# A change to a kernel

A Trainium2 kernel in raw Bass. Each change is traced through the code before it is run; then its result is given, and at the end why.

## The inputs

From the reference program:

~~~python
D_MODEL = 1024
BATCH = 1
SEQ = 256
DEPTH = 1
RET_HEADS = 4
RET_DK = 128
RET_DV = 256
RET_CHUNK = 128
ROPE_BASE = 10000.0
ATT_PATTERNS = ((128, 1), (512, 4), (2048, 16))
ATT_GROUPS = 3
ATT_HEADS_PER_GROUP = 4
ATT_HEADS = ATT_GROUPS * ATT_HEADS_PER_GROUP
ATT_DH = 128
ATT_QBLOCK = 128
REL_BUCKETS = 32
REL_MAX_EXACT = REL_BUCKETS // 2
REL_MAX_DIST = 2048
N_EXPERTS = 32
TOP_K = 4
D_EXPERT = D_MODEL
SWIGLU_LIMIT = 7.0
SWIGLU_ALPHA = 1.702
MOE_BLOCK = 128
EPS = 1e-6
GN_EPS = 1e-5
RET_QK_W = RET_HEADS * RET_DK
RET_V_W = RET_HEADS * RET_DV
ATT_W = ATT_HEADS * ATT_DH
ATT_OUT_W = ATT_HEADS_PER_GROUP * ATT_DH
IN_SPLITS = (RET_QK_W, RET_QK_W, RET_V_W, RET_V_W, ATT_W, ATT_W, ATT_W, D_MODEL, D_MODEL)
IN_W = 9728
DEPTH_2 = 2
N_MIXERS = 2
HEAD_DIM = 64
N_MIX_HEADS = 12
W_MIX = N_MIX_HEADS * HEAD_DIM
N_MEM_HEADS = 4
W_MEM = N_MEM_HEADS * HEAD_DIM
N_MEM = 256
GMLP_CHUNK = 128
MOBA_BLOCK = 256
MOBA_TOPK = 3
MOBA_Q_BLOCK = 64
LN_EPS = 1e-5
def setup_inputs(seed=0):
    out = dict(first_inputs(seed))
    for name, value in second_inputs(seed + 1).items():
        if name != "x":
            out[name + "_2"] = value
    return out
def setup_inputs(seed=0):
    import zlib
    import numpy as np
    out = dict(_drawn_inputs(seed))
    spreads = {}
    factors = {'g_mix': 4.208,
     'rel_bias': 5.609,
     'g_ffn': 3.565,
     'b_router': 5.51,
     'b_mlp1': 8.0,
     'b_mlp2': 45.157,
     'g_final': 2.715,
     'a_ln_v_g_2': 89.906,
     'a_ln_v_b_2': 91.574,
     'a_b_s_2': 8.948,
     'mem_2': 2.758,
     'w_mem_kv_2': 2.694}
    for name, (base, spread) in spreads.items():
        noise = np.random.default_rng([zlib.crc32(name.encode()), seed]).standard_normal(out[name].shape)
        drawn = base * np.exp(spread * noise) if base else spread * noise
        out[name] = __import__('jax').numpy.asarray(drawn.astype(out[name].dtype))
    for name, factor in factors.items():
        out[name] = (out[name] * factor).astype(out[name].dtype)
    return out
~~~

## The kernel

This version passes the check below. Parts that the changes do not touch are left out, as marked.

~~~python
import math
from contextlib import ExitStack
import numpy as np
import concourse.bass as bass
from concourse import mybir
FP32 = mybir.dt.float32
F32R = mybir.dt.float32r
I32 = mybir.dt.int32
ALU = mybir.AluOpType
ACT = mybir.ActivationFunctionType
AX = mybir.AxisListType
P = 128
S = 256
# ... lines 14 to 92 left out
        self.name, self.by, self.slots, self.units = name, by, slots, units
# ... lines 94 to 101 left out
        self.slots, self.units, self.released, self.raw_released = [], [], {}, {}
# ... lines 103 to 113 left out
        for part in range(parts):
# ... lines 115 to 135 left out
        job.bank, job.before = bank, self.last_in.get(bank)
# ... lines 137 to 230 left out
        self.full, self.part, self.taken = sem("full"), sem("part_done"), sem("slot_taken")
# ... lines 232 to 238 left out
    def wait_freed(self, eng, name):
        job = self.jobs.by_name[name]
        eng.wait_ge(self.freed[job.by], job.freed)
# ... lines 242 to 268 left out
        q, part, chunks, n = self.jobs.units[u]
# ... lines 270 to 290 left out
        units = jobs[0].units
# ... lines 292 to 371 left out
def mixer(nc, M, A, scratch):
    x_sb, bank, small = M["x"], M["bank"], M["small"]
# ... lines 374 to 463 left out
    units = [(h, t) for h in range(RH) for t in range(T)]
# ... lines 465 to 486 left out
    for u in range(len(units) + 1):
# ... lines 488 to 501 left out
        if u:
            jobs.add(f"ao{u - 1}", "dve", high=True)
# ... lines 504 to 516 left out
    with ctx:
# ... lines 518 to 532 left out
        def high_places(job, b, parts=None):
            parts = xh if parts is None else parts
            name = job.name
            if name.startswith("ao"):
# ... lines 537 to 674 left out
        def _(dve):
# ... lines 676 to 689 left out
            def divide(u):
                w = P * (units[u][1] + 1)
                wait_freed(dve, f"sb{u}")
                step(nc.vector.tensor_tensor(rsum[:, u % 2:u % 2 + 1], lsum[:, u % 2, 0:1], lsum[:, u % 2, 1:2], ALU.add))
                step(nc.vector.reciprocal(rsum[:, u % 2:u % 2 + 1], rsum[:, u % 2:u % 2 + 1]))
                pr = probs[:, u % 2, :, 0:w]
                nc.vector.tensor_scalar(pr, pr, rsum[:, u % 2:u % 2 + 1], None, ALU.mult).then_inc(probs_ready, 1)
# ... lines 697 to 721 left out
            for what, job in jobs.sequence():
                if what == "split":
# ... lines 724 to 727 left out
                    if job in divided_at:
                        divide(divided_at[job])
# ... lines 730 to 735 left out
                if job.hi:
# ... lines 737 to 740 left out
                    if name[:2] == "ao" and int(name[2:]) + 1 < len(units) and int(name[2:]) + 1 not in divided_at.values():
                        divide(int(name[2:]) + 1)
# ... lines 743 to 872 left out
        def _(pe):
# ... lines 874 to 881 left out
            for job in jobs.list:
# ... lines 883 to 1006 left out
                elif name.startswith("ao"):
# ... lines 1008 to 1053 left out
    x_sb, psum, bank, small = M["x"], M["psum"], M["bank"], M["small"]
# ... lines 1055 to 1083 left out
    ident, ones, before = const(M, "ident"), const(M, "ones"), const(M, "before")
# ... lines 1085 to 1113 left out
        def wait_freed(eng, name):
            job = jobs.by_name[name]
            eng.wait_ge(freed[job.by], job.freed)
# ... lines 1117 to 1496 left out
def layer(nc, M, A, i, out=None):
    x_sb, bank, small = M["x"], M["bank"], M["small"]
    ctx = ExitStack()
    RING_LAYER = 4
    QK = W_MIX // P
    CAT, HID, MEM = KC, KC, 2 * KC
    arena = M["shared"]
    high = ctx.enter_context(nc.sbuf_tensor(f"layer{i}_w_hi", [P, BUFFERS, UNIT], F32R))
    low = ctx.enter_context(nc.sbuf_tensor(f"layer{i}_w_lo", [P, BUFFERS, UNIT], F32R))
    both = ctx.enter_context(nc.sbuf_tensor(f"layer{i}_x_parts", [P, HID + FC2, 2, S], F32R))
    xh, xl = both[:, :, 0, :], both[:, :, 1, :]
    rows = free(M["base"], 0, 4, D)
    kmT, vm = free(M["kv"], 1024 * i, 2, N_MEM), free(M["kv"], 1024 * i + 512, 2, W_MEM)
    u_nat, wsT, v_nat, v_rows = free(arena, 0, T, W_MIX), free(arena, 1536, HEADS, P), free(arena, 3072, T, W_MIX), free(arena, 4608, 2, W_MIX)
    mem_nat = free(M["base"], 0, T, D)
    qT, kT, v_self = free(arena, 0, QK, S), free(arena, 1536, QK, S), free(arena, 3072, T, W_MIX)
    silu, hid, gated = free(arena, 0, 2, N), free(arena, 1024, 2, N), free(arena, 2048, 2, N)
    probs = free(arena, 6144, 2, 4, S)
    ws = free(arena, 6144, HEADS, P)
    probsT = free(arena, 8192, 2, 4, P)
    g_fin = final_gain(M)
    sums = M["psum"][:, 0:T * D].rearrange("p (t d) -> p t d", t=T)
    qmT = free(arena, 9216, 2, S)
    stats, mv, root = free(small, 0, T, 3, 6), free(small, 36, T, 2), small[:, 40:42]
    bsT, negmax, lsum = small[:, 44:56], free(small, 56, 2, 4), free(small, 64, 2, 4)
    sumsq, rstd = small[:, 72:74], small[:, 74:76]
    bs = M["b12"][:, 0:P]
    ident, upto, causal = const(M, "ident"), const(M, "upto"), const(M, "causal")
    jobs = Jobs(range(BANKS))
    w_kv, w_in = A["w_mem_kv_2"], A["b_w_in_2" if i else "a_w_in_2"][0]
    units = [("mem", 0, t) for t in range(T)]
    if i:
        units += [("self", c, t) for c in range(3) for t in range(T)]
    def scores(u):
        by = "act" if units[u][0] == "mem" else "dve"
        jobs.add(f"sa{u}", by)
        jobs.add(f"sb{u}", by)
    def weights_over(u):
        kind, c, t = units[u]
        for n in range(2 if kind == "mem" else t + 1):
            jobs.add(f"pT{u}:{n}", "act")
    def transposes(name):
        for t in range(T):
            for half in range(2):
                jobs.add(f"{name}{t}{half}", "dve", high=True)
    if i == 0:
        jobs.banks, jobs.first = list(range(BANKS // 2, BANKS)), 1
        transposes("xT")
        jobs.banks, jobs.turn = list(range(BANKS)), 0
        jobs.pair("vn0", "act", jobs.rows(w_in, W_MIX))
        transposes("memT")
        jobs.pair("vn1", "act", jobs.rows(w_in, W_MIX + N, W_MIX - N))
        jobs.add("km0", "act", jobs.wide(w_kv[0], 0))
        for n in range(3):
            jobs.add(f"wsT{n}", "dve")
        jobs.add("bsT", "dve")
        jobs.pair("un0", "act", jobs.rows(w_in, 0))
        jobs.pair("un1", "act", jobs.rows(w_in, N, W_MIX - N))
        jobs.add("qm", "act", jobs.wide(w_in, 2 * W_MIX))
        scores(0)
        scores(1)
        for n in range(3):
            jobs.add(f"sv{n}", "dve")
        jobs.pair("vm0", "act", jobs.rows(w_kv[0], W_MEM, W_MEM))
        weights_over(0)
        for n in range(3):
            jobs.add(f"mixT{n}", "dve", high=True)
        jobs.add("ao0", "dve", high=True)
        weights_over(1)
        jobs.add("ao1", "dve", high=True)
    else:
        transposes("xT")
        jobs.add("qm", "act", jobs.wide(w_in, 3 * W_MIX))
        fill = [(f"{what}{n}", at + WIDE * n) for n in range(3) for what, at in (("q_", 0), ("k_", W_MIX), ("v_", 2 * W_MIX))]
        def some():
            if fill:
                name, col = fill.pop(0)
                if name[0] == "v":
                    jobs.pair(name, "act", jobs.rows(w_in, col, WIDE))
                else:
                    jobs.add(name, "act", jobs.wide(w_in, col))
        some()
        for u in range(len(units) + 1):
            if u:
# ... lines 1581 to 1589 stand in the diff
                jobs.hold_last.add(next(job.name for job in reversed(jobs.list) if job.units and job.name[-2:] != "t1"))
        assert not fill
    for half in range(2):
        jobs.pair(f"pr{half}", "dve", jobs.rows(A["w_mix_out_2"][i], N * half), apart=half == 1, ahead=1 if i else 3)
    if i == 0:
        jobs.add("km1", "act", jobs.wide(w_kv[1], 0))
        transposes("yT")
        jobs.pair("vm1", "act", jobs.rows(w_kv[1], W_MEM, W_MEM))
    else:
        transposes("yT")
    w_ffn = A["w_ffn_in_2"][i]
    for n in range(F2 // WIDE):
        jobs.add(f"fg{n}", "dve", jobs.wide(w_ffn, WIDE * n), twin=True)
        jobs.add(f"fu{n}", "dve", jobs.wide(w_ffn, F2 + WIDE * n), twin=True)
    for half in range(2):
        jobs.pair(f"fo{half}", "dve", jobs.rows(A["w_ffn_out_2"][i], N * half), apart=half == 1)
    with ctx:
        def sem(name):
            return ctx.enter_context(nc.semaphore(f"layer{i}_{name}"))
        def only_first(name):
            return sem(name) if i == 0 else None
        slots = [(M["ahead"], 0), (M["ahead"], SLOT), (M["shared"], 9728), (M["kept"], 0)]
        stream = Stream(nc, sem, jobs, slots, RING_LAYER, high, low, M["ahead_here"][i])
        full, freed_by_act, freed_by_dve, wait_freed = stream.full, stream.freed["act"], stream.freed["dve"], stream.wait_freed
        xh_ready, hid_high, hid_low = sem("xh_ready"), sem("hid_high"), sem("hid_low")
        silu_ready, hid_ready, half_ready = sem("silu_ready"), sem("hid_ready"), sem("half_ready")
        squares_ready, mean_ready, fin_root_ready, fin_ready = only_first("squares_ready"), only_first("mean_ready"), only_first("fin_root_ready"), only_first("fin_ready")
        rows_here, mem_here, ws_here, v_rows_here, bs_here = sem("rows_here"), M["mem_here"], sem("ws_here"), sem("v_rows_here"), sem("bs_here")
        step_sem, var_ready, root_ready, v_ready = sem("dve_step"), sem("var_ready"), sem("root_ready"), sem("v_ready")
        squares = free(arena, 6144, T, D)
        max_ready, exp_ready, probs_ready, x_ready, out_done = sem("max_ready"), sem("exp_ready"), sem("probs_ready"), sem("x_ready"), sem("out_done")
        block = ctx.enter_context(nc.Block())
        def two_banks(job):
            return M["psum"][:, N * job.bank:N * job.bank + 2 * N].rearrange("p (a h s) -> p a h s", a=2, h=2)
        def two_parts(job, b, parts):
            name = job.name
            if name.startswith("ao"):
                kind, c, t = units[int(name[2:])]
                at = CAT + (QK if kind == "mem" else 2 * c)
                return parts[:, at:at + 2, P * t:P * t + P], b[:, 0:2 * P].rearrange("p (a s) -> p a s", a=2)
            if name.startswith("mixT"):
                at = CAT + 2 * int(name[4])
                return parts[:, at:at + 2, :], b.rearrange("p (a s) -> p a s", a=2)
            t, half = int(name[-2]), int(name[-1])
            at = 4 * half + (MEM if name[0] == "m" else 0)
            return parts[:, at:at + 4, P * t:P * t + P], b.rearrange("p (k s) -> p k s", k=4)
        @block.sync
        def _(sp):
            if i == 0:
                sp.dma_start(bs, A["a_b_s_2"][0]).then_inc(bs_here, 16)
            for q in range(stream.loaded, len(jobs.slots)):
                stream.load(sp, q)
            if out is None:
                for n, src in enumerate(first_slots(A, i + 1)):
                    old = max(q for q in range(len(jobs.slots)) if q % RING_LAYER == n)
                    sp.wait_ge(stream.lo_ready, jobs.slots[old][2][-1] + 1)
                    load_ahead(sp, M, i + 1, n, src)
            else:
                for t in range(T):
                    sp.wait_ge(x_ready, 2 * (T + t + 1))
                    sp.dma_start(out[0, P * t:P * t + P, :], x_sb[:, t, :]).then_inc(out_done, 16)
                sp.wait_ge(out_done, 16 * T)
        @block.gpsimd
        def _(pool):
            if i == 0:
                for n, name in enumerate(("a_ln_v_g_2", "a_ln_v_b_2")):
                    pool.dma_start(v_rows[:, n, :].unsqueeze(1), A[name][0:1, :].partition_broadcast(P)).then_inc(v_rows_here, 16)
                pool.wait_ge(squares_ready, T)
                pool.dma_start(ws, A["a_w_s_2"][0].rearrange("g t s -> t g s")).then_inc(ws_here, 16)
                pool.wait_ge(fin_ready, T)
                pool.wait_ge(full, jobs.full("memT11"))
            for n, name in enumerate(("ln_mix_g_2", "ln_mix_b_2", "ln_ffn_g_2", "ln_ffn_b_2")):
                pool.dma_start(rows[:, n, :].unsqueeze(1), A[name][i:i + 1, :].partition_broadcast(P)).then_inc(rows_here, 16)
            pool.wait_ge(rows_here, 64)
        @block.scalar
        def _(act):
            roots = [0]
            def take_root(t):
                roots[0] += 1
                act.wait_ge(var_ready, roots[0])
# ... lines 1670 to 1740 left out
                elif name.startswith("km"):
                    last = nc.scalar.copy(free(M["kv"], 1024 * int(name[2]), 2, N_MEM), pair)
                elif name.startswith("vm"):
                    last = nc.scalar.copy(free(M["kv"], 1024 * int(name[2]) + 512, 2, W_MEM)[:, int(name[4]), :], b[:, 0:W_MEM])
                elif name.startswith("q_"):
                    n = int(name[2])
                    last = nc.scalar.mul(qT[:, 2 * n:2 * n + 2, :], pair, DH ** -0.5)
                elif name.startswith("k_"):
                    n = int(name[2])
                    last = nc.scalar.copy(kT[:, 2 * n:2 * n + 2, :], pair)
                elif name.startswith("v_"):
                    n, t = int(name[2]), int(name[4])
                    last = nc.scalar.copy(v_self[:, t, WIDE * n:WIDE * n + WIDE], b[:, 0:WIDE])
                elif name.startswith("pT"):
                    n = int(name.split(":")[1])
                    last = nc.scalar.copy(probsT[:, n], b.rearrange("p (h s) -> p h s", h=4))
                last.then_inc(freed_by_act, 1)
        @block.vector
        def _(dve):
            step = Chain(dve, step_sem)
            roots = [0]
            def final_norm():
                dve.wait_ge(squares_ready, T)
                nc.vector.tensor_scalar(rstd, sumsq, 1.0 / D, EPS, ALU.mult, ALU.add).then_inc(mean_ready, 1)
                dve.wait_ge(fin_root_ready, 1)
                step(nc.vector.reciprocal(rstd, rstd))
                dve.wait_ge(M["fin_here"], 16)
                for t in range(T):
                    nc.vector.scalar_tensor_tensor(x_sb[:, t, :], sums[:, t, :], rstd[:, t:t + 1], g_fin, ALU.mult, ALU.mult).then_inc(fin_ready, 1)
            def norm(t, pieces, v, g, b, ready):
                step(nc.vector.bn_aggr(mv[:, t, :], stats[:, t, 0:pieces, :]))
                nc.vector.tensor_scalar(mv[:, t, 1:2], mv[:, t, 1:2], LN_EPS, None, ALU.add).then_inc(var_ready, 1)
                step.mark(nc.vector.scalar_tensor_tensor(v, v, mv[:, t, 0:1], g, ALU.subtract, ALU.mult))
                roots[0] += 1
                dve.wait_ge(root_ready, roots[0])
                step(nc.vector.reciprocal(root[:, t:t + 1], root[:, t:t + 1]))
                w = v.shape[1] // 2
                for half in range(2):
                    cols = slice(w * half, w * half + w)
                    nc.vector.scalar_tensor_tensor(v[:, cols], v[:, cols], root[:, t:t + 1], b[:, cols], ALU.mult, ALU.add).then_inc(ready, 1)
            def divide(u):
                kind, c, t = units[u]
                w = S if kind == "mem" else P * (t + 1)
                if kind == "mem":
                    wait_freed(dve, f"sb{u}")
                else:
                    dve.wait_ge(exp_ready, 2 * (u - T) + 2)
                step(nc.vector.reciprocal(lsum[:, u % 2, :], lsum[:, u % 2, :]))
                pr = probs[:, u % 2, :, 0:w]
                nc.vector.tensor_tensor(pr, pr, lsum[:, u % 2, :].unsqueeze(2).to_broadcast([P, 4, w]), ALU.mult).then_inc(probs_ready, 1)
            twins = [0]
            def halves_of(job, dst):
                twins[0] += 1
                dve.wait_ge(half_ready, twins[0])
                dst = dst.rearrange("p (a s) -> p a s", a=2)
                nc.vector.tensor_tensor(dst, dst, two_banks(job)[:, :, 0, :], ALU.add).then_inc(freed_by_dve, 1)
            def hidden_low(n):
                dve.wait_ge(hid_ready, n + 1)
                dve.wait_ge(hid_high, n + 1)
                places = (slice(None), slice(HID + 2 * n, HID + 2 * n + 2), slice(None))
                nc.vector.tensor_tensor(xl[places], hid[:, n % 2, :].rearrange("p (a s) -> p a s", a=2), xh[places].bitcast(FP32), ALU.subtract).then_inc(hid_low, 1)
            for what, job in jobs.sequence("sb"):
                if what == "split":
                    if job or i:
                        stream.split_low(dve, job)
                    continue
                name, b = job.name, bank[job.bank]
                pair = b.rearrange("p (a s) -> p a s", a=2)
                if name == "xT00" and i == 0:
                    final_norm()
                    stream.split_low(dve, 0)
                if name == "km0":
                    step.sync()
                    dve.wait_ge(v_rows_here, 32)
                    for tile in range(T):
                        norm(tile, 2, v_nat[:, tile, :], v_rows[:, 0, :], v_rows[:, 1, :], v_ready)
                if name == "pr0t0":
                    dve.wait_ge(rows_here, 64)
                if job.hi:
                    dve.wait_ge(full, job.index + 1)
# ... lines 1821 to 1828 stand in the diff
                    wait_freed(dve, name)
                    step.mark(nc.vector.bn_stats(stats[:, t, n, :], v_nat[:, t, N * n:min(N * n + N, W_MIX)]))
                    continue
                if name[:2] in ("sa", "sb"):
                    u, part = int(name[2:]), "ab".index(name[1])
                    kind, c, t = units[u]
                    dve.wait_ge(full, job.index + 1)
                    src = pair
                    if kind == "self":
                        w = P * (t + 1)
                        src = probs[:, u % 2, 2 * part:2 * part + 2, 0:w]
                        mask = causal[:, S - w:S].unsqueeze(1).to_broadcast([P, 2, w])
# ... lines 1841 to 1848 stand in the diff
                if name.startswith("fg"):
                    n = int(name[2:])
                    halves_of(job, gated[:, n % 2, :])
                    continue
                dve.wait_ge(full, job.index + 1)
                if name.startswith("wsT"):
                    n = int(name[3])
                    nc.vector.tensor_tensor(wsT[:, 4 * n:4 * n + 4, :], b.rearrange("p (g s) -> p g s", g=4), upto.unsqueeze(1).to_broadcast([P, 4, P]), ALU.mult).then_inc(freed_by_dve, 1)
                elif name == "bsT":
                    nc.vector.tensor_copy(bsT, b[:, 0:HEADS]).then_inc(freed_by_dve, 1)
                elif name.startswith("sv"):
                    n = int(name[2])
                    wait_freed(dve, "bsT")
                    wait_freed(dve, "un1t1")
                    for j in range(4):
                        g = 4 * n + j
                        cols = u_nat[:, :, DH * g:DH * g + DH]
                        last = nc.vector.scalar_tensor_tensor(cols, b.rearrange("p (g c d) -> p g c d", g=4, c=T)[:, j], bsT[:, g:g + 1], cols, ALU.add, ALU.mult)
                    last.then_inc(freed_by_dve, 1)
                    if n != 1:
                        divide(n // 2)
                elif name[:2] in ("pr", "fo"):
                    half, t = int(name[2]), int(name[4])
                    cols = x_sb[:, t, N * half:N * half + N]
                    nc.vector.scalar_tensor_tensor(cols, cols, ALPHA, b, ALU.mult, ALU.add).then_inc(freed_by_dve, 1)
                    dve.wait_ge(freed_by_dve, job.freed)
                    step.mark(nc.vector.bn_stats(stats[:, t, half, :], cols))
                    if half:
                        step.sync()
                        r = 0 if name[0] == "p" else 2
                        norm(t, 2, x_sb[:, t, :], rows[:, r, :], rows[:, r + 1, :], x_ready)
                elif name.startswith("fu"):
                    n = int(name[2:])
                    halves_of(job, hid[:, n % 2, :])
                    wait_freed(dve, name)
                    dve.wait_ge(silu_ready, n + 1)
                    nc.vector.tensor_tensor(hid[:, n % 2, :], silu[:, n % 2, :], hid[:, n % 2, :], ALU.mult).then_inc(hid_ready, 1)
                    if n:
                        hidden_low(n - 1)
                    if n == F2 // WIDE - 1:
                        hidden_low(n)
        @block.tensor
        def _(pe):
            def pair_of(job, at, ready=None, part=slice(None)):
                other = jobs.by_name[job.name[:-1] + "1"]
                if not part.start:
                    stream.start(pe, other)
                stream.natural(pe, (job, other), [bank[j.bank][:, 0:jobs.slots[j.slots[0]][1].shape[2]] for j in (job, other)], xh[:, at:, :], xl[:, at:, :], ready, part)
            early = f"pT{len(units) - 1}:0" if i else "ao1"
            begun = slice(0, 2)
            short = {"qm": 5, "ao7": 1, "yT10": 5, "fg0": 3} if i else {"xT00": 8, "vn0t0": 5, "pT0:0": 2}
            def joined(n):
                wait_freed(pe, "ao1" if n == 3 else f"mixT{n}")
            for job in jobs.list:
                name, b = job.name, bank[job.bank]
                if job.units and name[-2:] == "t1":
                    continue
                if name == early:
                    first = jobs.by_name["pr0t0"]
                    stream.start(pe, first)
                    if i:
                        wait_freed(pe, f"ao{units.index(('self', 1, 1))}")
# ... lines 1911 to 1916 stand in the diff
                    continue
                stream.start(pe, job)
                if name in short:
                    keep_busy(nc, M, b, short[name])
                if name[:2] in ("xT", "yT"):
                    t, half = int(name[2]), int(name[3])
                    if name[0] == "y":
                        pe.wait_ge(x_ready, 2 * t + half + 1)
                    elif i == 0:
                        pe.wait_ge(fin_ready, t + 1)
                    for k in range(4):
                        at = N * half + P * k
                        last = nc.tensor.transpose(b[:, P * k:P * k + P], x_sb[:, t, at:at + P], ident)
                elif name.startswith("memT"):
                    t, half = int(name[4]), int(name[5])
                    pe.wait_ge(mem_here, 16)
                    for k in range(4):
                        at = N * half + P * k
                        last = nc.tensor.transpose(b[:, P * k:P * k + P], mem_nat[:, t, at:at + P], ident)
                elif name[:2] in ("vn", "un", "v_"):
                    wait_freed(pe, "xT11")
                    pair_of(job, 0)
                    continue
                elif name[:2] in ("q_", "k_", "qm"):
                    wait_freed(pe, "xT11")
                    stream.transposed(pe, job, b, xh, xl)
                    continue
                elif name.startswith("km"):
                    wait_freed(pe, "memT11")
                    stream.transposed(pe, job, b, xh[:, MEM:MEM + KC, :], xl[:, MEM:MEM + KC, :])
                    continue
                elif name.startswith("vm"):
                    pair_of(job, MEM)
                    continue
                elif name.startswith("wsT"):
                    n = int(name[3])
                    pe.wait_ge(ws_here, 16)
                    for j in range(4):
                        last = nc.tensor.transpose(b[:, P * j:P * j + P], ws[:, 4 * n + j, :], ident)
                elif name == "bsT":
                    pe.wait_ge(bs_here, 16)
                    last = nc.tensor.transpose(b[:, 0:HEADS], bs, ident[0:HEADS, 0:HEADS])
                elif name[:2] in ("sa", "sb"):
                    u, part = int(name[2:]), "ab".index(name[1])
                    kind, c, t = units[u]
                    q_, k_, at, w = (qmT, kmT, 0, S) if kind == "mem" else (qT, kT, 2 * c, P * (t + 1))
                    wait_freed(pe, "qm" if kind == "mem" else f"k_{c}")
                    r = slice(DH * part, DH * part + DH)
                    for n in range(2):
                        last = nc.tensor.matmul(b[:, S * n:S * n + w], q_[r, at + n, P * t:P * t + P], k_[r, at + n, 0:w], start=True, stop=True)
                elif name.startswith("pT"):
                    u, n = (int(v) for v in name[2:].split(":"))
                    pe.wait_ge(probs_ready, u + 1)
                    for h in range(4):
                        last = nc.tensor.transpose(b[:, P * h:P * h + P], probs[:, u % 2, h, P * n:P * n + P], ident)
                elif name.startswith("ao"):
                    u = int(name[2:])
                    kind, c, t = units[u]
                    blocks = 2 if kind == "mem" else t + 1
                    wait_freed(pe, f"pT{u}:{blocks - 1}")
                    if kind == "self":
                        wait_freed(pe, f"v_{c}t1")
                    v = vm if kind == "mem" else v_self
                    for n in range(2):
                        for part in range(2):
                            for m in range(blocks):
                                at = (0 if kind == "mem" else 4 * c * DH) + DH * (2 * n + part)
                                last = nc.tensor.matmul(b[DH * part:DH * part + DH, P * n:P * n + P], v[:, m, at:at + DH], probsT[:, m, 2 * part + n, :],
                                                        start=m == 0, stop=m == blocks - 1)
                elif name.startswith("sv"):
                    n = int(name[2])
                    pe.wait_ge(v_ready, 2 * T)
                    wait_freed(pe, f"wsT{n}")
                    for j in range(4):
                        g = 4 * n + j
                        last = nc.tensor.matmul(b[:, T * DH * j:T * DH * (j + 1)], wsT[:, g, :], v_nat[:, :, DH * g:DH * g + DH], start=True, stop=True)
                elif name.startswith("mixT"):
                    n = int(name[4])
                    wait_freed(pe, f"sv{n}")
                    for a in range(2):
# ... lines 1997 to 2020 left out
        psum = ctx.enter_context(nc.psum_tensor("psum", [P, BANKS * N], FP32))
# ... lines 2022 to 2064 left out
~~~

## The check

Each version is built for the chip and then run in the instruction-level simulator with its race detector on. The run must end, and the outputs must be finite and agree with the reference within bounds. A version can fail by a data race, a semaphore race, a deadlock, NaN or inf, wrong values, a read of memory that it has not written, or a refusal by the build. The simulator fills memory that was never written with NaN and refuses most reads of bytes that still belong to an earlier tile. The race detector takes semaphore waits and drains, with what follows from them, as order. Queue order serves between TensorE's matmuls and transposes, except in the row-tile case below; on another engine it does not order a compute instruction's write after an earlier compute instruction's read, whatever the distance. It also counts as data races, when nothing orders them, two engines on one PSUM bank and 32-partition quadrant, reads included; two matmuls from different row tiles of one tiling mode into one bank and quadrant; and two Pool instructions in which different Q7 cores both read or both write the same 16 partitions, the cores being counted from each operand's start partition. A wait on an engine's compute instruction covers its earlier compute instructions. Most reads of SBUF or PSUM bytes last written under another tensor's name are refused, padding included.

## Change 1, to the kernel above

~~~diff
--- before.py
+++ after.py
@@ -1581,9 +1581,9 @@
                 weights_over(u - 1)
             if u < len(units):
                 scores(u)
+            some()
             if u:
                 jobs.add(f"ao{u - 1}", "dve", high=True)
-            some()
             if u == len(units) - 3:
                 some()
             elif u < len(units) - 2:
@@ -1821,8 +1821,6 @@
                     dve.wait_ge(xh_ready, job.hi)
                     dst, src = two_parts(job, b, xl)
                     nc.vector.tensor_tensor(dst, src, two_parts(job, b, xh)[0].bitcast(FP32), ALU.subtract).then_inc(freed_by_dve, 1)
-                    if name[:2] == "ao" and i and int(name[2:]) + 1 < len(units):
-                        divide(int(name[2:]) + 1)
                     continue
                 if name.startswith("vn"):
                     n, t = int(name[2]), int(name[4])
@@ -1841,8 +1839,8 @@
                         nc.vector.tensor_tensor(src, pair[:, :, 0:w], mask, ALU.add).then_inc(freed_by_dve, 1)
                         dve.wait_ge(freed_by_dve, job.freed)
                     nc.vector.tensor_reduce(negmax[:, u % 2, 2 * part:2 * part + 2], src, AX.X, ALU.max, negate=True).then_inc(max_ready, 1)
-                    if name == "sb0" and i:
-                        divide(0)
+                    if part and i:
+                        divide(u)
                     continue
                 if job.by != "dve":
                     continue
@@ -1911,6 +1909,7 @@
                     pair_of(first, CAT, None if i else joined, begun)
                 if name == "pr0t0":
                     if i:
+                        wait_freed(pe, "ao6")
                         keep_busy(nc, M, bank[jobs.by_name["ao6"].bank], 1)
                         wait_freed(pe, f"ao{len(units) - 1}")
                     pair_of(job, CAT, None if i else joined, slice(begun.stop, None))
~~~

### Trace

1. The hunks.
   - Job list, i = 1: `some()` moves from after `ao{u-1}` to before it. This changes queue positions and bank turns.
   - DVE `ao` tail: `divide(u+1)` is removed. It touches `lsum`, `probs` and `probs_ready`.
   - DVE `sb` tail: `divide(0)` becomes `divide(u)` for every `sb`.
   - PE at `pr0t0`: `wait_freed(pe, "ao6")` is added before `keep_busy`.

2. Fill schedule. There are 2 + 6 = 8 units, and `fill` holds 9. The first `some()` gives q_0; u=0 k_0; u=1 v_0; u=2 q_1; u=3 k_1; u=4 v_1; u=5 q_2 and k_2; u=6 v_2. `assert not fill` holds. Scores of unit 2 need k_0, of unit 4 k_1, of unit 6 k_2, and all are listed earlier. ao2 (u=3) needs v_0, ao4 (u=5) v_1, ao6 (u=7) v_2, also earlier. `hold_last` runs for u = 0..4 and still picks the job just popped, since `ao` jobs carry no units.

3. Does the number of divides or their order change? Formerly they were 0, then u+1 after each of ao0..ao6. Now each of sb0..sb7 does one. That is eight in ascending order, so `pe.wait_ge(probs_ready, u + 1)` keeps its meaning.

4. Does `divide(u)` read before exp is done? For mem units, `wait_freed(dve, "sb{u}")` waits for ACT's release, the exp reader. For self units, `exp_ready` must reach 2(u−2)+2: 2 for u=2, 8 for u=5, 12 for u=7. These waits travel inside `divide`, so none is lost with the move.

5. Can the new wait deadlock? In DVE order for u=3 come sa3 (masked add, negmax), sb3 (the same), then `divide(3)`, which waits for ACT's exp 3. Exp needs `max_ready`, incremented just before. ACT jobs listed earlier are pT2 copies, sa3 and so on; pT2 needs `probs_ready` 3, given by `divide(2)` at sb2. PE reaches sb3 after pT2 and never needs ao2's low half before it. k_1 now sits between sb3 and ao2, after the waiting point on all three queues. u=7 is alike: pT6 needs `probs_ready` 7 from sb6. No cycle appears in the printed order. Where `sequence("sb")` drops held splits, and the ACT exp lines, are left out; the printed lines show no split that exp waits for.

6. What did the old position imply? `probs_ready` u+1 formerly proved ao(u−1)'s low half was read. The users of that are PSUM reuse and xh/xl reads. Ordinary jobs go through `stream.start`. At the early point pT7:0, `wait_freed(pe, "ao5")` precedes `pair_of(first, CAT, ..., begun)`, and a DVE count covers ao0..ao4. At `pr0t0`, ao7 is awaited before the rest. Only `keep_busy` on ao6's bank used the implied order; the new `wait_freed(pe, "ao6")` supplies it. After ao6 come pT7:0, pT7:1, ao7, pr0t0, pr0t1, which is five of eight banks, so a simple turn does not reuse ao6's bank.

7. WAR on `probs[u%2]`. The masked add of sa(u) waits `full` for sa(u), and PE issued pT(u−2) earlier. The Trainium skill's TensorE page says matmuls complete in program order, so those reads are over. `divide(u)` follows exp(u) in the same slot, and pT(u) follows `probs_ready`.

8. `negmax[u%2]` is rewritten at u+2, after `divide(u)` waited for exp(u). `lsum[u%2]` is written by exp(u+2) only after `max_ready` of u+2, which DVE increments after `divide(u)`; a wait on that covers the earlier reads.

9. `probsT` is one buffer. ao(u−1) reads it on PE; ACT's pT(u) copy waits for PE's pT(u). In the new list ao(u−1) still precedes pT(u), because `weights_over(u)` belongs to the next trip. Closed by PE order plus `full`.

10. In `divide`, `step(...)` on the reciprocal stands before the multiply as before, and the operands are unchanged SBUF tiles. The `ao` low half waits `xh_ready` at `job.hi`, a value built from the list. Moving q/k/v ahead of `ao` changes which banks they take; `job.before` follows, and the job total before `pr0` is unchanged, leaving the later twin turns as they were.

11. Weighing: the riskiest place is `keep_busy` writing ao6's bank, closed by the added wait. Next is DVE waiting for exp at `sb`, whose dependencies all stand earlier, with the hidden split placement as the residue. The forecast is a pass.

Verdict before the run: it passes the check (chance of passing: 80 in 100).

### Result

The version passed the check.

## Why change 1 passed

A near version failed with a data race:

~~~text
PsumBankConflict: PSUM bank conflict (core 0): PE WRITE(psum) and the earlier DVE READ(psum) both use PSUM bank 2, partitions 0-31, and nothing orders them: the earlier instruction is DVE instruction #989 and engine PE is only synchronized with DVE instructions through #988.
Prior Instruction I-9603 : DVE TensorTensor wait:S[layer1_xh_ready]>=11 out=[dt.float32r@layer1_x_parts_set+6400:[[15360, 128], [512, 2], [1, 128]]] in=[dt.float32@psum_set+1024:[[4096, 128], [1, 256]], dt.float32@layer1_x_parts_set+6144:[[15360, 128], [512, 2], [1, 128]]] op=AluOpType.subtract  update:S[layer1_freed_by_dve]++1
[cut]
~~~

From that version to this one:

~~~diff
--- before.py
+++ after.py
@@ -1910,4 +1910,5 @@
                 if name == "pr0t0":
                     if i:
+                        wait_freed(pe, "ao6")
                         keep_busy(nc, M, bank[jobs.by_name["ao6"].bank], 1)
                         wait_freed(pe, f"ao{len(units) - 1}")
~~~

The weakest place is `keep_busy(nc, M, bank[jobs.by_name["ao6"].bank], 1)`, which makes PE write `ao6`'s PSUM bank just before `pr0t0`. In the old kernel `divide(7)` stood after `ao6`'s low-half subtract on DVE. PE's `pe.wait_ge(probs_ready, u + 1)` for `pT7:0`, value 8, therefore covered that read. Now `divide(u)` runs at `sb7`, before `ao6`, so `probs_ready` 8 says nothing about it. The earlier wait reaches only `ao5`, and the wait for `ao7` comes after `keep_busy`. The added `wait_freed(pe, "ao6")` orders the write, because the subtract itself increments `freed_by_dve`.

The near version lacks only that line. Its message names a DVE subtract, #989, with PE synchronized only through #988. The output offset 6400 is 12*512 + 256: the low part of row 12 = 8 + 2*2, t = 0, which is unit 6. Its PSUM offset 1024 is bank 2. The PE write is likely the `keep_busy` one; the message does not name it. The rule is in the message and in the Trainium skill's PSUM page: two engines on one bank and quadrant need an order.

The other divide waits travel inside `divide`, and every projection is still listed before its consumer.

On a chip. No chip run of this version is shown, and a pass in the simulator leaves that open.

The trace in hindsight. Step 6 decided it: it found that `probs_ready` no longer covers `ao6`'s low-half read and that only `keep_busy` depended on it. Its count stands: `pT7:0`, `pT7:1`, `ao7`, `pr0t0` and `pr0t1` are five jobs. The fill order, the `exp_ready` values 2, 8 and 12, and the eight divides also recount correctly. Step 5 rested on the left-out exp lines and `sequence`, and steps 2, 6 and 10 on the left-out `Jobs`, `start` and `keep_busy` code. The pass settles the open doubt about a hidden split placement for this build in the simulator.

To carry over. When an instruction that signals a semaphore moves ahead of a PSUM read it used to follow, list the later writes to that bank on other engines that relied on the signal, helper writes such as `keep_busy` included, and find a wait that covers the read itself.
